# A change to a kernel

A Trainium2 kernel in raw Bass. Each change is traced through the code before it is run; then its result is given, and at the end why.

## The inputs

From the reference program:

~~~python
D_MODEL = 1024
BATCH = 1
SEQ = 128
DEPTH = 2
DEC_BATCH = 1
DEC_SEQ = 2048
PAST_LEN = 128
GRID_W = 64
D_MIX = D_MODEL
BRANCH_W = D_MIX // 4
Q_BLOCK = 128
ROPE_THETA = 10000.0
EPS = 1e-6
MLA_V = 64
MLA_HEADS = BRANCH_W // MLA_V
MLA_NOPE = 64
MLA_ROPE = 32
MLA_QK = MLA_NOPE + MLA_ROPE
MLA_Q_RANK = 192
MLA_KV_RANK = 128
MLA_W = MLA_HEADS * MLA_V
SSD_P = 64
SSD_HEADS = BRANCH_W // SSD_P
SSD_W = SSD_HEADS * SSD_P
SSD_GROUPS = 2
SSD_N = 64
SSD_CONV = 3
SSD_CHUNK = 128
SSD_CONV_CH = SSD_W + 2 * SSD_GROUPS * SSD_N
CF_W = BRANCH_W
CF_K = 31
GQA_HD = 64
GQA_HEADS = BRANCH_W // GQA_HD
GQA_KV_HEADS = 2
GQA_W = GQA_HEADS * GQA_HD
SPLITS = (MLA_Q_RANK, MLA_KV_RANK, MLA_ROPE, MLA_W,
          SSD_CONV_CH, 2 * SSD_HEADS, SSD_W,
          CF_W, CF_W, CF_W,
          GQA_W, GQA_KV_HEADS * GQA_HD, GQA_KV_HEADS * GQA_HD, GQA_W)
IN_W = sum(SPLITS)
kernel_name = 'hybrid_diffusion_mla_ssd_conformer_gqa'
~~~

The reference program's inputs, by name, type and shape:

~~~text
x_prompt: float32 [1, 128, 1024]
x_sample: float32 [1, 2048, 1024]
cache_mla_ckv: float32 [1, 2, 128, 128]
cache_mla_krope: float32 [1, 2, 128, 32]
cache_gqa_k: float32 [1, 2, 128, 2, 64]
cache_gqa_v: float32 [1, 2, 128, 2, 64]
state_ssd: float32 [1, 2, 2, 4, 64, 64]
c: float32 [1, 1024]
c_ctx: float32 [1024]
w_mod: float32 [2, 1024, 3072]
b_mod: float32 [2, 3072]
norm_g: float32 [2, 1024]
w_in: float32 [2, 1024, 2920]
w_out: float32 [2, 1024, 1024]
mla_q_norm_g: float32 [2, 192]
mla_w_uq: float32 [2, 192, 384]
mla_kv_norm_g: float32 [2, 128]
mla_w_ukv: float32 [2, 128, 512]
mla_q_head_g: float32 [2, 96]
mla_k_head_g: float32 [2, 96]
ssd_conv_w: float32 [2, 3, 512]
ssd_conv_b: float32 [2, 512]
ssd_dt_bias: float32 [2, 2, 4]
ssd_a_log: float32 [2, 2, 4]
ssd_d: float32 [2, 4]
ssd_norm_g: float32 [2, 256]
cf_conv_w: float32 [2, 31, 256]
cf_conv_b: float32 [2, 256]
cf_ln_g: float32 [2, 256]
cf_ln_b: float32 [2, 256]
gqa_q_g: float32 [2, 64]
gqa_k_g: float32 [2, 64]
~~~

## The kernel

This version passes the check below. Parts that the changes do not touch are left out, as marked.

~~~python
from contextlib import ExitStack
import numpy as np
import concourse.bass as bass
from concourse import mybir
F32 = mybir.dt.float32
F32R = mybir.dt.float32r
I32 = mybir.dt.int32
ALU = mybir.AluOpType
ACT = mybir.ActivationFunctionType
AX = mybir.AxisListType
P = 128
D = 1024
DC = D // P
DEPTH = 2
LAT = 2048
NLAT = LAT // P
NT = NLAT + 1
# ... lines 18 to 30 left out
KEYS = (NLAT + 1) * P
NMLA = 4
PART_LOADS = ((32, 80), (32, 16))
KW = 31
# ... lines 35 to 50 left out
START = 1
# ... lines 52 to 87 left out
class Banks:
    def __init__(self, nc, x, size):
        self.banks = [[x.enter_context(nc.semaphore(f"bank{b}_{i}")) for i in range(size[b])] for b in range(2)]
# ... lines 91 to 96 left out
    def name(self):
        self.named[self.turn] += 1
        return self.banks[self.turn][self.named[self.turn] - 1]
    def set_back(self, pool, both=False):
        for b in range(2):
            if both or b != self.turn:
                for sem in self.banks[b][:self.named[b]]:
                    pool.sem_clear(sem)
                    pool.sem_inc(sem, START)
class Scope:
    def __init__(self, nc, x, tag, banks=None):
        self.nc, self.x, self.tag, self.sems, self.banks = nc, x, tag, [], banks and banks.take()
    def sb(self, name, shape, dt=F32):
        return self.x.enter_context(self.nc.sbuf_tensor(f"{self.tag}_{name}", shape, dt))
    def ps(self, name, shape):
        return self.x.enter_context(self.nc.psum_tensor(f"{self.tag}_{name}", shape, F32))
    def sem(self, name):
        if self.banks:
            return self.banks.name()
# ... lines 116 to 122 left out
    def block(self):
        if not self.banks:
# ... lines 125 to 145 left out
def modulation_phase(nc, A, K, S, W):
    RING, NB = 4, 6
    with ExitStack() as x:
# ... lines 149 to 161 left out
        small, cond, tanhed, silued, rowed, turned, kept, spread, gated, dch = (
            s.sem(n) for n in ("small", "cond", "tanhed", "silued", "rowed", "turned", "kept", "spread", "gated", "dch"))
# ... lines 164 to 171 left out
        def _(sp):
            def load(i):
                sp.dma_start(w[i % RING][:, :], A["w_mod"][i // DC, (i % DC) * P:(i % DC + 1) * P, :]).then_inc(loaded[i % RING], 16)
            with nc.allow_non_contiguous_dma(reason="small vectors, channels on partitions"):
                sp.dma_start(cc[:, 0, :], A["c"][0].rearrange("(c p) -> p c", p=P)).then_inc(cond, 16)
                sp.dma_start(cc[:, 1, :], A["c_ctx"].rearrange("(c p) -> p c", p=P)).then_inc(cond, 16)
                for i in range(RING):
                    load(i)
# ... lines 180 to 184 left out
            for i in range(RING, DEPTH * DC):
                sp.wait_ge(used, i - RING + 1 + START)
                load(i)
            sp.wait_ge(zeroed, 1 + START)
            W.load_first(sp, A, 0)
            with nc.allow_non_contiguous_dma(reason="narrow zero columns"):
                for a, e in ((0, KW // 2), (KW // 2 + LAT, KW // 2 + YC_CTX), (KW // 2 + YC_CTX + P, S.GR.shape[-1])):
# ... lines 192 to 199 left out
        def _(pool):
            pool.memset(zeros[:, :], 0.0).then_inc(zeroed, 1)
            K.banks.set_back(pool, both=True)
        @block.tensor
        def _(pe):
            def turn(l):
# ... lines 206 to 212 left out
                mm.then_inc(turned, 1)
# ... lines 214 to 243 left out
        def _(dve):
# ... lines 245 to 251 left out
            for l in range(DEPTH):
# ... lines 253 to 259 left out
                dve.wait_ge(turned, l + 1 + START)
# ... lines 261 to 267 left out
                            step(ins)
                emit(ins, kept, dve, l + 1)
def halves(ap, b):
    q = ap.shape[-1] // 4
    return ap.rearrange("p h (a b q) -> p h a b q", a=2, b=2, q=q)[:, :, :, b, :]
HB = D // 2
GROUP = 2 * P
NGRP = LAT // GROUP
XC_CTX, YC_CTX = LAT + 1, LAT + KW // 2
CHANNELS = ((C_GL, 256), (C_V, 256), (B_XBC, 512))
GATES = ((A_G, 256), (B_Z, 256), (C_G, 256), (D_G, 256))
HEADS = ((A_Q, A_G - A_Q), (B_DT, NDT), (D_Q, D_G - D_Q))
def load_weight_rows(sp, A, l, parts, c, raw, loaded):
    at = 0
    for first, width in parts:
        sp.dma_start(raw[:, at:at + width], A["w_in"][l][c * P:(c + 1) * P, first:first + width]).then_inc(loaded, 16)
        at += width
class InputWeights:
    def __init__(self, nc, x, K, l):
        self.s = Scope(nc, x, f"w_in{l}")
        self.raw = [self.s.sb(f"raw{i}", [P, D]) for i in range(4)]
        self.loaded = K.w_loaded.sems[4 * l:4 * l + 4]
    def load_first(self, sp, A, l):
# ... lines 291 to 296 stand in the diff
class FirstHead:
    def __init__(self, nc, x, l):
        s = Scope(nc, x, f"first{l}")
        self.K1 = s.sb("K1", [P, KEYS], F32R)
        self.Q1 = s.sb("Q1", [P, LAT], F32R)
class OutputAhead:
    def __init__(self, nc, x, l, spare):
        s = Scope(nc, x, f"ahead{l}")
        self.hi, self.lo = s.sb("hi", [P, DC, D], F32R), s.sb("lo", [P, DC, D], F32R)
        self.ng, self.lg, self.lb = (s.sb(n, [P, 256]) for n in ("ng", "lg", "lb"))
        self.raw = [spare[1], spare[3]]
        self.G = [t[:, :] for t in self.raw]
        self.O = [t[:, 0:768] for t in (spare[0], spare[2])]
        self.C = [t[:, 768:D].rearrange("p (f t) -> p f t", f=2) for t in (spare[0], spare[2])]
def h_loads(sweep, n):
    return sweep * ((NT + 1) // 2 if n % 2 == 0 else NT // 2) + n // 2 + 1
def split_high(act, hi, raw, c, width, done):
    act.activation(hi[:, c, 0:width], raw[:, 0:width], ACT.Copy).then_inc(done, 1)
def split_low(dve, hi, lo, raw, c, width, done):
    dve.tensor_tensor(lo[:, c, 0:width], raw[:, 0:width], hi[:, c, 0:width].bitcast(F32), ALU.subtract).then_inc(done, 1)
def channels_phase(nc, A, K, S, l, xin, W):
    hi, lo, hi_next, lo_next = W.hi[0], W.lo[0], W.hi[1], W.lo[1]
    with ExitStack() as x:
# ... lines 320 to 326 stand in the diff
        TG = s.sb("TG", [P, 2, GROUP])
        pss, pv, pr, ptmp = (s.sb(n, [P, 1]) for n in ("pss", "pv", "pr", "ptmp"))
        cw = s.sb("cw", [P, 4, 3])
        cb = s.sb("cb", [P, 4])
# ... lines 331 to 337 stand in the diff
        md = [K.mod[:, l, 1 if m == CTX else 0, :] for m in range(NT)]
        def subs(g):
            return range(2 * g, min(2 * g + 2, NT))
        def width(g):
            return GROUP if g < NGRP else P + 2
        @block.sync
        def _(sp):
            def load_x(m):
                if m >= 2:
                    sp.wait_ge(q["turned"], m - 1 + START)
                sp.dma_start(xt[m % 2][:, :], xin[m * P:(m + 1) * P, :]).then_inc(q[f"x_loaded{m % 2}"], 16)
            load_x(0)
            load_x(1)
            with nc.allow_non_contiguous_dma(reason="taps, channels on partitions"):
                for f in range(4):
                    sp.dma_start(cw[:, f, :], A["ssd_conv_w"][l][:, f * P:(f + 1) * P].rearrange("k p -> p k")).then_inc(q["taps"], 16)
                sp.dma_start(cb[:, :], A["ssd_conv_b"][l].rearrange("(f p) -> p f", p=P)).then_inc(q["taps"], 16)
            def store_h(m):
                sp.wait_ge(q["lo_ready"], m + 1 + START)
                g, u = divmod(m, 2)
                for part, t in enumerate((hh, hl)):
                    sp.dma_start(S.HT[m, :, part, :], t[g % 2][:, u, :, :].rearrange("p c t -> p (c t)").bitcast(F32)).then_inc(q[f"h_stored{g % 2}"], 16)
            def prepared(g):
                for m in subs(g):
                    if m + 2 < NT:
                        load_x(m + 2)
                    store_h(m)
            load_x(2)
            for c in range(4, DC):
                sp.wait_ge(q["w_lo"], c - 3 + START)
                load_weight_rows(sp, A, l, CHANNELS, c, W.raw[c - 4], q[f"rest_loaded{c - 4}"])
                if c == 5:
                    load_x(3)
            for m in range(2):
                store_h(m)
            def store_x(g):
                sp.wait_ge(q["xc_ready"], g + 1 + START)
                sp.dma_start(S.XC[:, :, g * GROUP:g * GROUP + width(g)].rearrange("f p t -> p f t"),
                             XY[:, :, 0:width(g)]).then_inc(q["xc_stored"], 16)
            def load_next(c):
# ... lines 378 to 383 stand in the diff
                if g == 0:
                    sp.wait_ge(q["w_lo"], DC + START)
                if g < 4:
                    load_next(2 * g)
                    load_next(2 * g + 1)
                n = len(subs(g)) * P
                at = g * GROUP if g < NGRP else YC_CTX
                sp.wait_ge(q["g_ready"], g + 1 + START)
                sp.dma_start(S.GR[:, :, KW // 2 + at:KW // 2 + at + n].rearrange("f p t -> p f t"), TG[:, :, 0:n]).then_inc(q["g_stored"], 16)
# ... lines 393 to 398 stand in the diff
            sp.wait_ge(q["xc_stored"], 16 * (NGRP + 1) + START)
        @block.gpsimd
# ... lines 401 to 406 stand in the diff
                pe.wait_ge(q["xn_ready"], m + 1 + START)
                if m:
                    pe.wait_ge(q["hf_steps"], DC * m + START)
                for c in range(DC):
                    mm = pe.transpose(pT[:, c * P:(c + 1) * P], xt[m % 2][:, c * P:(c + 1) * P], K.ident[:, :])
                mm.then_inc(q["turned"], 1)
            def free(k):
                if k < 6:
                    return
                g, i = divmod(k - 6, 4)
                name, value = (("tanh_ready", g + 1), ("g_ready", g + 1), ("xb_ready", 2 * g + 1), ("xb_ready", 2 * g + 2))[i]
                pe.wait_ge(q[name], value + START)
            turn(0)
            turn(1)
            for g in range(NGRP + 1):
                n = len(subs(g))
                pe.wait_ge(q["lo_ready"], 2 * g + n + START)
                if g < NGRP:
                    turn(2 * g + 2)
                for i in range(4):
                    k = 4 * g + i
                    free(k)
                    out = bank[k % 6]
                    for f in range(2):
                        cols = slice((2 * i + f) * P, (2 * i + f + 1) * P)
                        for c in range(DC):
                            if g == 0 and i == 0 and f == 0:
                                pe.wait_ge(q["w_lo"], c + 1 + START)
                            H, L = hh[g % 2][:, 0:n, c, :], hl[g % 2][:, 0:n, c, :]
# ... lines 436 to 439 left out
                    mm.then_inc(q[("gl_done", "v_done", "xb_done", "xb_done")[i]], 1)
# ... lines 441 to 443 left out
        def _(act):
            def square(m):
                act.wait_ge(q[f"x_loaded{m % 2}"], 16 * (m // 2 + 1) + START)
                if m >= 2:
                    act.wait_ge(q["lo_ready"], m - 1 + START)
# ... lines 449 to 455 left out
            def evac(m):
                g, u = divmod(m, 2)
                act.wait_ge(q["turned"], m + 1 + START)
                if u == 0 and g >= 2:
                    act.wait_ge(q["xb_done"], 2 * g - 2 + START)
                    act.wait_ge(q[f"h_stored{g % 2}"], 64 * (g // 2) + START)
                if m >= 2:
                    act.wait_ge(q["lo_ready"], m - 1 + START)
                for c in range(DC):
                    act.activation(hf[m % 2][:, c * P:(c + 1) * P], pT[:, c * P:(c + 1) * P], ACT.Identity,
                                   scale=md[m][:, c:c + 1], bias=md[m][:, DC + c:DC + c + 1]).then_inc(q["hf_steps"], 1)
                act.wait_ge(q["hf_steps"], DC * (m + 1) + START)
                act.activation(hh[g % 2][:, u, :, :].rearrange("p c t -> p (c t)"), hf[m % 2][:, :], ACT.Copy).then_inc(q["hi_ready"], 1)
            def glu(g):
                n = len(subs(g)) * P
                act.wait_ge(q["gl_done"], g + 1 + START)
                act.wait_ge(q["g_stored"], 16 * g + START)
                act.activation(TG[:, :, 0:n], bank[4 * g % 6][:, :, 0:n], ACT.Tanh, scale=0.5).then_inc(q["tanh_ready"], 1)
            def history(g):
                old = XB[(g - 1) % 2]
                act.wait_ge(q["xb_ready"], 2 * g + START)
# ... lines 477 to 479 left out
            def evac_x(g, j):
                n = len(subs(g)) * P
                at = 2 if g < NGRP else 3
                act.wait_ge(q["xb_done"], 2 * g + j + 1 + START)
                if g >= 2 and j == 0:
                    act.wait_ge(q["xy_ready"], g - 1 + START)
                act.activation(XB[g % 2][:, 2 * j:2 * j + 2, at:at + n], bank[(4 * g + 2 + j) % 6][:, :, 0:n], ACT.Copy).then_inc(q["xb_ready"], 1)
# ... lines 487 to 495 left out
            for c in range(DC):
                act.wait_ge(W.loaded[c] if c < 4 else q[f"rest_loaded{c - 4}"], 16 * len(CHANNELS) + START)
                split_high(act, hi, W.raw[c % 4], c, D, q["w_hi"])
# ... lines 499 to 502 left out
            for g in range(NGRP + 1):
                first = 2 * g + 2
                if g < NGRP:
# ... lines 506 to 514 left out
                if 1 <= g <= 4:
                    for c in (2 * g - 2, 2 * g - 1):
                        act.wait_ge(q[f"next_loaded{c % 2}"], 16 * len(GATES) * (c // 2 + 1) + START)
                        split_high(act, hi_next, W.raw[c % 2], c, D, q["next_hi"])
                if g < NGRP and first + 1 < NT:
# ... lines 520 to 526 left out
            silu(NGRP)
        @block.vector
        def _(dve):
# ... lines 530 to 545 left out
            def low(m):
                g, u = divmod(m, 2)
                dve.wait_ge(q["hi_ready"], m + 1 + START)
                flat = [t[g % 2][:, u, :, :].rearrange("p c t -> p (c t)") for t in (hl, hh)]
                dve.tensor_tensor(flat[0], hf[m % 2][:, :], flat[1].bitcast(F32), ALU.subtract).then_inc(q["lo_ready"], 1)
            def glu(g):
                n = len(subs(g)) * P
                dve.wait_ge(q["tanh_ready"], g + 1 + START)
                dve.wait_ge(q["v_done"], g + 1 + START)
                dve.scalar_tensor_tensor(TG[:, :, 0:n], TG[:, :, 0:n], 1.0, bank[(4 * g + 1) % 6][:, :, 0:n],
                                         ALU.add, ALU.mult).then_inc(q["g_ready"], 1)
            def conv_x(g):
                X, w_ = XB[g % 2], width(g)
                dve.wait_ge(q["xb_ready"], 2 * g + 2 + START)
                dve.wait_ge(q["hist_ready" if g else "padded"], max(g, 1) + START)
                if g == NGRP:
# ... lines 562 to 587 left out
            dve.wait_ge(q["taps"], 16 * 5 + START)
            setup(dve.tensor_scalar(cw[:, :, :], cw[:, :, :], 0.5, None, ALU.mult))
            setup(dve.tensor_scalar(cb[:, :], cb[:, :], 0.5, None, ALU.mult))
            for c in range(DC):
                dve.wait_ge(q["w_hi"], c + 1 + START)
                split_low(dve, hi, lo, W.raw[c % 4], c, D, q["w_lo"])
# ... lines 594 to 596 left out
            for g in range(NGRP + 1):
                first = 2 * g + 2
                if g < NGRP:
                    if first + 1 < NT:
                        rms_scale(first + 1)
                    low(first)
                if g:
                    conv_x(g - 1)
                glu(g)
                if 1 <= g <= 4:
                    for c in (2 * g - 2, 2 * g - 1):
                        dve.wait_ge(q["next_hi"], c + 1 + START)
                        split_low(dve, hi_next, lo_next, W.raw[c % 2], c, D, q["next_lo"])
                if g:
                    conv_silu(g - 1)
                if g < NGRP and first + 1 < NT:
                    if first + 2 < NT:
                        rms_scale(first + 2)
                    low(first + 1)
            conv_x(NGRP)
            conv_silu(NGRP)
def gates_phase(nc, A, K, S, l, W):
    hi, lo, hi_next, lo_next = W.hi[1], W.lo[1], W.hi[0], W.lo[0]
    wide = sum(w for _, w in HEADS)
    ALL = YC_CTX + P
# ... lines 622 to 636 stand in the diff
        loads = lambda n: h_loads(2 * l, n)
# ... lines 638 to 647 stand in the diff
                if c >= 2:
                    sp.wait_ge(q["next_lo"], c - 1 + START)
                with nc.allow_non_contiguous_dma(reason="eight step columns"):
                    load_weight_rows(sp, A, l, HEADS, c, W.raw[c % 2], q[f"next_loaded{c % 2}"])
            load_next(0)
            load_next(1)
            def store_conv(i):
                sp.wait_ge(q["conv_ready"], i + 1 + START)
                sp.dma_start(S.YC[:, :, i * WIN:(i + 1) * WIN].rearrange("f p t -> p f t"), GY[:, :, :]).then_inc(q["conv_stored"], 16)
# ... lines 657 to 663 stand in the diff
            store_conv(1)
            sp.wait_ge(q["gt_stored0"], 16 * (NT + 1) // 2 + START)
            sp.wait_ge(q["gt_stored1"], 16 * NLAT // 2 + START)
# ... lines 667 to 678 stand in the diff
                pe.wait_ge(ht_loaded[n % 2], 16 * loads(n))
                for h in range(2):
                    k = 2 * n + h
                    if k >= 8:
                        pe.wait_ge(q["gt_ready"], k - 7 + START)
                    cols = slice(h * HB, (h + 1) * HB)
                    for c in range(DC):
                        H, L = ht[n % 2][:, 0, c, :], ht[n % 2][:, 1, c, :]
                        pe.matmul(b[k % 8][:, :], H, hi[:, c, cols], start=(c == 0), stop=False)
                        pe.matmul(b[k % 8][:, :], H, lo[:, c, cols], start=False, stop=False)
                        mm = pe.matmul(b[k % 8][:, :], L, hi[:, c, cols], start=False, stop=(c == DC - 1))
                    mm.then_inc(q["done"], 1)
        @block.scalar
        def _(act):
            for k in range(2 * NT):
                act.wait_ge(q["done"], k + 1 + START)
                if k >= 2:
                    act.wait_ge(q["gt_ready"], k - 1 + START)
                act.activation(TH[k % 2][:, :], b[k % 8][:, :], ACT.Tanh, scale=0.5).then_inc(q["tanh_ready"], 1)
                if k % 2 and 6 <= k < 6 + 2 * DC:
                    c = (k - 6) // 2
                    act.wait_ge(q[f"next_loaded{c % 2}"], 16 * len(HEADS) * (c // 2 + 1) + START)
                    split_high(act, hi_next, W.raw[c % 2], c, wide, q["next_hi"])
        @block.vector
# ... lines 703 to 709 stand in the diff
                    dve.wait_ge(q[f"win_loaded{i}"], 16 + START)
                    dve.wait_ge(q["conv_stored"], 16 * i + START)
                for f in range(2):
                    y = GY[:, f, :]
                    if k == 0:
                        conv(dve.tensor_scalar(y, win[i][:, f, 0:WIN], fw[:, f, 0:1], fb[:, f:f + 1], ALU.mult, ALU.add))
                        continue
                    final = k == KW - 1 and f == 1
                    if final:
                        conv.settle()
                    ins = dve.scalar_tensor_tensor(y, win[i][:, f, k:k + WIN], fw[:, f, k:k + 1], y, ALU.mult, ALU.add)
                    if final:
                        ins.then_inc(q["conv_ready"], 1)
# ... lines 723 to 729 stand in the diff
                    dve.wait_ge(q["tanh_ready"], k + 1 + START)
                    if h == 0 and n >= 2:
# ... lines 732 to 738 stand in the diff
                    if k % 2 and 6 <= k < 6 + 2 * DC:
                        c = (k - 6) // 2
                        dve.wait_ge(q["next_hi"], c + 1 + START)
                        split_low(dve, hi_next, lo_next, W.raw[c % 2], c, wide, q["next_lo"])
def heads_phase(nc, A, K, S, l, W):
    hi, lo = W.hi[0], W.lo[0]
    NE = A_G + NDT
    with ExitStack() as x:
        s = Scope(nc, x, f"head{l}", K.banks)
        wuq = s.sb("wuq", [QK, 2, 4 * QK])
        wukv = s.sb("wukv", [P, 4 * P])
        gq = s.sb("gq", [P, QR])
# ... lines 751 to 757 stand in the diff
        junk = [s.sb(f"junk{i}", [P, A_G]) for i in range(2)]
        ss, v, r, tmp = (s.sb(n, [P, 16]) for n in ("ss", "v", "r", "tmp"))
        krss = [s.sb(f"krss{i}", [P, 1]) for i in range(2)]
        ql = s.sb("ql", [P, QR])
        ck = s.sb("ck", [P, KVR])
        LT = s.sb("LT", [P, 3, P])
        qsq = s.sb("qsq", [P, 4, QK])
        KV = s.sb("KV", [P, 4, P])
        ksq = s.sb("ksq", [P, 4, NOPE])
        gsq = [s.sb(f"gsq{i}", [P, 6, HD]) for i in range(2)]
        QKt = s.sb("QKt", [P, 8, QK])
        GN = s.sb("GN", [P, 6, HD])
        GR = s.sb("GR", [P, 6, HD])
        t1 = s.sb("t1", [P, 6, HD])
        t2 = s.sb("t2", [P, 6, HD])
        m1 = s.sb("m1", [P, 8, ROPE])
        m2 = s.sb("m2", [P, 8, ROPE])
        QST = s.sb("QST", [QK, 2, 4, P], F32R)
        KST = s.sb("KST", [QK, 2, 4, P], F32R)
        GST = s.sb("GST", [P, 3, 2, P], F32R)
        bE, bD, bL, bU, bK, bQ, bR, bG = (s.ps(n, [P, 512]) for n in ("bE", "bD", "bL", "bU", "bK", "bQ", "bR", "bG"))
        names = ("small gains_loaded gains rp_loaded0 rp_loaded1 t0_done t3_done s1_done s2_done s3_done s5_done "
                 "e0_ready e3_ready lt_ready sq_ready qst_ready kst_ready gst_ready qlow_ready klow_ready glow_ready "
                 "norm_steps qlck_ready q_steps qk_ready qkr_ready g_steps gn_ready gr_ready "
                 "dt_stored0 dt_stored1 v3_stored0 v3_stored1 v_stored q_stored k_stored g_stored out_stored").split()
        q = {n: s.sem(n) for n in names}
        ht_loaded = K.ht_loaded
        loads = lambda n: h_loads(2 * l + 1, n)
        block = s.block()
        @block.sync
        def _(sp):
            def load_rope(n):
                sp.dma_start(rp[n % 2][:, :], A["rope"][n * P:(n + 1) * P, :]).then_inc(q[f"rp_loaded{n % 2}"], 16)
            with nc.allow_non_contiguous_dma(reason="broadcast gains"):
                sp.dma_start(wuq[:, :, :], A["mla_w_uq"][l].rearrange("(a p) n -> p a n", a=2)).then_inc(q["small"], 16)
                sp.dma_start(wukv[:, :], A["mla_w_ukv"][l]).then_inc(q["small"], 16)
                sp.dma_start(gq[:, :], A["mla_q_norm_g"][l].partition_broadcast(P)).then_inc(q["gains_loaded"], 16)
                sp.dma_start(gkv[:, :], A["mla_kv_norm_g"][l].partition_broadcast(P)).then_inc(q["gains_loaded"], 16)
                for i, (mla, gqa) in enumerate((("mla_q_head_g", "gqa_q_g"), ("mla_k_head_g", "gqa_k_g"))):
                    sp.dma_start(qkg[:, i, :], A[mla][l].partition_broadcast(P)).then_inc(q["gains_loaded"], 16)
                    sp.dma_start(gg[:, i, :], A[gqa][l].partition_broadcast(P)).then_inc(q["gains_loaded"], 16)
            load_rope(0)
            load_rope(1)
            for n in range(NT + 2):
                if n < NT:
                    rows = slice(n * P, (n + 1) * P)
                    sp.wait_ge(q["e0_ready"], n + 1 + START)
                    sp.dma_start(S.DT[rows, :], E0[n % 2][:, A_G:NE]).then_inc(q[f"dt_stored{n % 2}"], 16)
                if 1 <= n <= NT:
                    sp.wait_ge(q["sq_ready"], n + START)
                    sp.dma_start(S.V[0:4, :, n, :].rearrange("h p d -> p h d"), KV[:, :, NOPE:P]).then_inc(q["v_stored"], 16)
                if n < NT:
                    sp.wait_ge(q["e3_ready"], n + 1 + START)
                    for o in range(2):
# ... lines 812 to 816 left out
                if n >= 2:
# ... lines 818 to 824 left out
                                 KST[:, :, :, :].rearrange("r s h t -> r (s h) t").bitcast(F32)).then_inc(q["k_stored"], 16)
                    sp.wait_ge(q["glow_ready"], m + 1 + START)
                    for o in range(2):
                        part = slice(o * HD, (o + 1) * HD)
                        sp.dma_start(S.QG[o, :, :, :, tok].rearrange("k s r t -> r (k s) t"),
                                     GST[part, 0:2, :, :].rearrange("r k s t -> r (k s) t").bitcast(F32)).then_inc(q["g_stored"], 16)
                        sp.dma_start(S.KG[o, :, :, key].rearrange("s r t -> r s t"),
                                     GST[part, 2, :, :].bitcast(F32)).then_inc(q["g_stored"], 16)
                if n == CTX:
                    sp.dma_start(A["new_mla_krope"][0, l], E0[n % 2][:, A_R:A_R + ROPE]).then_inc(q["out_stored"], 16)
                    sp.dma_start(A["new_gqa_v"][0, l], E3[n % 2][:, 6:8, :]).then_inc(q["out_stored"], 16)
                    sp.wait_ge(q["qlck_ready"], n + 1 + START)
                    sp.dma_start(A["new_mla_ckv"][0, l], ck[:, :]).then_inc(q["out_stored"], 16)
                if n == NT:
                    sp.wait_ge(q["gn_ready"], NT + START)
                    sp.dma_start(A["new_gqa_k"][0, l], GN[:, 4:6, :]).then_inc(q["out_stored"], 16)
            sp.wait_ge(q["dt_stored0"], 16 * (NT + 1) // 2 + START)
            sp.wait_ge(q["dt_stored1"], 16 * NLAT // 2 + START)
            sp.wait_ge(q["v3_stored0"], 32 * (NT + 1) // 2 + START)
            sp.wait_ge(q["v3_stored1"], 32 * NLAT // 2 + START)
            for name, per in (("v_stored", 16), ("q_stored", 16), ("k_stored", 16), ("g_stored", 64)):
                sp.wait_ge(q[name], per * NT + START)
# ... lines 847 to 858 stand in the diff
                for c in range(DC):
                    H, L = ht[n % 2][:, 0, c, :], ht[n % 2][:, 1, c, :]
                    pe.matmul(out, H, hi[:, c, a:e], start=(c == 0), stop=False)
                    pe.matmul(out, H, lo[:, c, a:e], start=False, stop=False)
                    mm = pe.matmul(out, L, hi[:, c, a:e], start=False, stop=(c == DC - 1))
                return mm
            for n in range(NT + 2):
                if n < NT:
                    pe.wait_ge(ht_loaded[n % 2], 16 * loads(n))
                    pe.wait_ge(q["e0_ready"], n + START)
                    project(n, bE[:, 0:NE], 0, NE).then_inc(q["t0_done"], 1)
                if 1 <= n <= NT:
                    pe.wait_ge(q["small"], 32 + START)
                    pe.wait_ge(q["lt_ready"], n + START)
                    pe.wait_ge(q["qk_ready"], n - 1 + START)
                    pe.wait_ge(q["sq_ready"], n - 1 + START)
                    for a in range(2):
                        pe.matmul(bU[:, 0:4 * QK], LT[0:QK, a, :], wuq[:, a, :], start=(a == 0), stop=(a == 1))
                    pe.matmul(bK[:, :], LT[:, 2, :], wukv[:, :], start=True, stop=True).then_inc(q["s2_done"], 1)
                if n >= 2:
                    pe.wait_ge(q["qkr_ready"], n - 1 + START)
                    pe.wait_ge(q["klow_ready"], n - 2 + START)
# ... lines 881 to 889 left out
                if n < NT:
                    pe.wait_ge(q["e3_ready"], n + START)
                    project(n, bD[:, :], NE, NE + 512).then_inc(q["t3_done"], 1)
# ... lines 893 to 898 left out
        def _(act):
            def square(out, src, n, total):
                return act.activation(out, src, ACT.Square, scale=float(n) ** -0.5, accum_out=total)
            for n in range(NT + 2):
# ... lines 903 to 919 left out
                if n >= 2:
# ... lines 921 to 926 left out
                    act.wait_ge(q["g_stored"], 64 * (n - 2) + START)
                    act.activation(GST[:, :, 0, :], bG[:, 0:3 * P].rearrange("p (k t) -> p k t", k=3), ACT.Copy).then_inc(q["gst_ready"], 1)
                if n < NT:
                    act.wait_ge(q["t3_done"], n + 1 + START)
# ... lines 931 to 1018 left out
    before = [g for g in range(h % 2, h + 1, 2)]
    return l * 2 * (first + rest) + sum(first if g < NMLA else rest for g in before)
def scan_phase(nc, A, K, S, l, F, spare):
# ... lines 1022 to 1025 left out
    BACK = [CTX] + list(range(NLAT - 1, -1, -1))
    FWD = [CTX] + list(range(NLAT))
    PIECES = [(1537, NT * P + 2), (1025, 1537), (513, 1025), (1, 513)]
    with ExitStack() as x:
        s = Scope(nc, x, f"scan{l}", K.banks)
# ... lines 1031 to 1035 left out
        SB = s.sb("SB", [P, NLAT, W4])
# ... lines 1037 to 1061 left out
        names = ("small skip_loaded zeroed s_loaded z_loaded x_loaded0 x_loaded1 x_loaded2 x_loaded3 t_ready u_ready ln_ready "
                 "init_turned init_ready da_ready sums_done factors_ready weights_ready turned xt_ready xd_ready "
# ... lines 1064 to 1083 left out
        def _(sp):
            with nc.allow_non_contiguous_dma(reason="narrow rows"):
# ... lines 1086 to 1096 left out
            for i in range(1, 4):
                a, b = PIECES[i]
                sp.dma_start(X[:, :, a:b], S.XC[:, :, a:b].rearrange("f p t -> p f t")).then_inc(q[f"x_loaded{i}"], 16)
                if i == 1:
                    with nc.allow_non_contiguous_dma(reason="broadcast gain"):
# ... lines 1102 to 1132 left out
        def _(pool):
# ... lines 1134 to 1139 left out
            K.banks.set_back(pool)
# ... lines 1141 to 1144 left out
        def _(pe):
            def turn(i):
# ... lines 1147 to 1153 left out
                mm.then_inc(q["turned"], 1)
# ... lines 1155 to 1212 left out
            for i in range(NLAT):
# ... lines 1214 to 1230 left out
            pe.wait_ge(q["bs_ready"], NLAT - 1 + START)
# ... lines 1232 to 1239 left out
            pe.wait_ge(q["bs_ready"], NLAT + START)
# ... lines 1241 to 1250 left out
        def _(act):
# ... lines 1252 to 1256 left out
            def copy(i):
                act.wait_ge(q["turned"], i + 1 + START)
# ... lines 1259 to 1326 left out
        def _(dve):
# ... lines 1328 to 1347 left out
            emit(dve.tensor_copy(SB[:, NLAT - 1, :], pY[:, W4:2 * W4]), q["init_ready"], dve, 2)
# ... lines 1349 to 1357 left out
            def update(new, old, decay, made_, done):
                for h in range(4):
                    ins = dve.scalar_tensor_tensor(diagonal(new, h), diagonal(old, h), decay[h // 2 * HD:h // 2 * HD + HD, h:h + 1],
                                                   diagonal(made_, h), ALU.mult, ALU.add)
                    if h == 3:
                        ins.then_inc(done, 1)
            def first_state(new, made_, done):
# ... lines 1365 to 1367 left out
                ins.then_inc(done, 1)
# ... lines 1369 to 1388 left out
            for i in range(NLAT):
                n = BACK[i]
                if i + 1 < NLAT:
# ... lines 1392 to 1403 left out
            def weigh(k):
                n = FWD[k]
                if k == 0:
                    dve.wait_ge(q["xt_ready"], NT + START)
                    dve.wait_ge(q["bst_done"], NLAT + START)
# ... lines 1409 to 1411 left out
            def masks(k):
                dve.wait_ge(q["scores_done"], k + 1 + START)
                banks = pG[:, :].rearrange("p (g c) -> p g c", g=2)[:, :, 0:P]
                dve.tensor_tensor(G[:, :, :, :], banks.unsqueeze(1).broadcast_to([P, 2, 2, P]),
# ... lines 1416 to 1454 left out
def attention_phase(nc, A, K, S, l, F, O, spare):
    NKT = NLAT + 1
# ... lines 1457 to 1467 left out
    with ExitStack() as x:
        s = Scope(nc, x, f"attn{l}", K.banks)
# ... lines 1470 to 1492 left out
        names = ("v_loaded0 v_loaded1 zeroed ones ones_set st_done exp_done pv_done acc_done "
                 "p1_done red_done negm_ready mrow_done mrow_ready ot_copied den_done rden_ready turned o_ready "
# ... lines 1495 to 1497 left out
        def loads(h, part):
            return head_loads(l, h, part)
        @block.sync
        def _(sp):
# ... lines 1502 to 1516 left out
            with nc.allow_non_contiguous_dma(reason="broadcast gains"):
# ... lines 1518 to 1561 left out
        def _(pool):
            def load(h):
                par, (a, b) = h % 2, K.qk_loaded[h % 2]
                if is_mla(h):
                    khi, klo, qhi, qlo = S.KM[0, h], S.KM[1, h], S.QM[0, h], S.QM[1, h]
                    if h:
                        pool.dma_start(K1[par][0:QK, :], khi[:, 0:KEYS]).then_inc(a, 16)
                        pool.dma_start(Q1[par][0:QK, :], qhi[:, 0:LAT]).then_inc(a, 16)
                    pool.dma_start(K2[par][0:QK, :], klo[:, 0:KEYS]).then_inc(b, 16)
                    pool.dma_start(Q2[par][0:QK, :], qlo[:, 0:LAT]).then_inc(b, 16)
                else:
                    o, pair = h % 2, (h - NMLA) // 2
                    khi, klo, qhi, qlo = S.KG[pair, 0], S.KG[pair, 1], S.QG[o, pair, 0], S.QG[o, pair, 1]
                    keys, toks = slice(0, KEYS), slice(0, LAT)
                    for half in range(2):
                        pool.dma_start(K1[par][half * HD:(half + 1) * HD, :], khi[:, keys]).then_inc(a, 16)
                    pool.dma_start(Q1[par][0:HD, :], qhi[:, toks]).then_inc(a, 16)
                    pool.dma_start(Q2[par][HD:P, :], qhi[:, toks]).then_inc(a, 16)
                    pool.dma_start(Q1[par][HD:P, :], qlo[:, toks]).then_inc(a, 16)
                    pool.dma_start(K2[par][HD:P, :], klo[:, keys]).then_inc(b, 16)
            zero, summed, ones = Chain(pool, q["zeroed"]), Chain(pool, q["c_summed"]), Chain(pool, q["ones"])
            load(0)
# ... lines 1584 to 1586 left out
            load(1)
            K.banks.set_back(pool)
# ... lines 1589 to 1592 left out
            for h in range(2, NH):
# ... lines 1594 to 1597 left out
                load(h)
        @block.tensor
        def _(pe):
# ... lines 1601 to 1664 left out
            def turn(B):
# ... lines 1666 to 1669 left out
                mm.then_inc(q["turned"], 1)
# ... lines 1671 to 1694 left out
            pe.wait_ge(K.qk_loaded[0][0], loads(0, 0))
# ... lines 1696 to 1698 left out
            pe.wait_ge(K.qk_loaded[0][1], loads(0, 1))
            pe.wait_ge(q["ones"], 2 + START)
            for B in range(NSB):
# ... lines 1702 to 1706 left out
                if b == PER - 1 and not last:
                    for part in range(2):
                        pe.wait_ge(K.qk_loaded[(h + 1) % 2][part], loads(h + 1, part))
# ... lines 1710 to 1743 left out
        def _(act):
# ... lines 1745 to 1757 left out
            def copy_ot(B):
                act.wait_ge(q["pv_done"], (B + 1) * NKT + START)
                if B:
                    act.wait_ge(q["turned"], B + START)
                act.activation(OTs[:, :], OT[:, :], ACT.Copy).then_inc(q["ot_copied"], 1)
            def output(B, half):
                act.wait_ge(q["turned"], B + 1 + START)
# ... lines 1765 to 1875 left out
def output_phase(nc, A, K, S, l, xin, xout, ahead, W):
    with ExitStack() as x:
        s = Scope(nc, x, f"out{l}", K.banks)
# ... lines 1879 to 1899 left out
        pg_ready, lo_ready = s.sem("pg_ready"), s.sem("lo_ready")
# ... lines 1901 to 1907 left out
        def walk(eng, body):
            for n in range(2):
                body(n, n, 0, True, True)
            with eng.Fori(0, NLAT // 2 - 2) as j:
                for u in range(2):
                    body(j * 2 + (u + 2), u, j + 1, True, True)
            body(NLAT - 2, 0, NLAT // 2 - 1, True, True)
            body(NLAT - 1, 1, NLAT // 2 - 1, True, False)
            body(CTX, 0, NLAT // 2, False, False)
        @block.sync
        def _(sp):
            def load(n, par):
                rows = bass.ds(n * P, P)
                sp.dma_start(C[par][:, :, :], S.YC[:, :, bass.ds(YC_CTX if is_ctx(n) else n * P, P)].rearrange("f p t -> p f t")).then_inc(loaded[par], 16)
                sp.dma_start(O[par][:, :], S.O[rows, :]).then_inc(loaded[par], 16)
                sp.dma_start(G[par][:, :], S.G[rows, :]).then_inc(loaded[par], 16)
# ... lines 1924 to 1926 left out
            load(2, 0)
            load(3, 1)
            for k in range(2):
                sp.dma_start(gate[:, k, :], S.GATE[2 * l + k, :, :]).then_inc(gains, 16)
            def load_later(n, par):
                sp.wait_ge(og_ready, n - 1 + START)
                sp.wait_ge(pg_ready, 2 * n - 2 + START)
                load(n, par)
# ... lines 1935 to 1944 left out
            if W is not None:
                W.load_first(sp, A, l + 1)
            with sp.Fori(0, NLAT // 2 - 3) as j:
                for u in range(2):
                    body(j * 2 + (u + 2), u, True, True)
            body(NLAT - 4, 0, True, True)
            body(CTX - 3, 1, True, True)
            body(NLAT - 2, 0, False, True)
            body(NLAT - 1, 1, False, True)
            body(CTX, 0, False, False)
            sp.wait_ge(stored[0], 16 * (NT + 1) // 2 + START)
            sp.wait_ge(stored[1], 16 * NLAT // 2 + START)
        @block.tensor
        def _(pe):
            def turn_conv(n, par, cnt):
                pe.wait_ge(loaded[par], cnt * 48 + START)
                pe.wait_ge(lo_ready, (0 if isinstance(n, int) and n < 2 else n - 1) + START)
# ... lines 1962 to 1970 left out
            def body(n, par, cnt, turn_next=True, conv_next=True):
                pe.wait_ge(lo_ready, n + 1 + START)
# ... lines 1973 to 1989 left out
            with pe.Fori(0, NLAT // 2 - 2) as j:
                for u in range(2):
                    body(j * 2 + (u + 2), u, j + 1)
            body(NLAT - 2, 0, NLAT // 2 - 1)
            body(NLAT - 1, 1, NLAT // 2 - 1, True, False)
            body(CTX, 0, NLAT // 2, False, False)
# ... lines 1996 to 2011 left out
        def _(dve):
# ... lines 2013 to 2037 left out
            def low(n, par):
                dve.wait_ge(ot_ready, n + 1 + START)
                emit(dve.tensor_tensor(oTl[par][:, :, :].rearrange("p c t -> p (c t)"), pT[par][:, :],
                                       oTh[par][:, :, :].rearrange("p c t -> p (c t)").bitcast(F32), ALU.subtract),
                     lo_ready, dve, n + 1)
# ... lines 2043 to 2058 left out
        def _(pool):
# ... lines 2060 to 2069 left out
            def body(n, par, j, more, ahead):
                if ahead:
                    gates(n + 2, par, j + 1)
                if isinstance(n, int) and n == 1:
                    K.banks.set_back(pool)
            walk(pool, body)
INPUTS = {
# ... lines 2077 to 2084 left out
    "cf_conv_w": (DEPTH, KW, 256), "cf_conv_b": (DEPTH, 256), "cf_ln_g": (DEPTH, 256),
# ... lines 2086 to 2092 left out
class Scratch:
    def __init__(self, nc):
# ... lines 2095 to 2103 left out
        self.HT = dram("HT", NT, P, 2, DC * P)
        self.GATE = dram("GATE", 2 * DEPTH, P, D)
        self.XC = dram("XC", 4, P, NT * P + 2)
        self.GR = dram("GR", 2, P, YC_CTX + P + 1 + KW - 1)
# ... lines 2108 to 2110 left out
class Persistent:
    def __init__(self, nc, x):
        def sb(name, shape):
            return x.enter_context(nc.sbuf_tensor(name, shape, F32))
# ... lines 2115 to 2119 left out
        self.banks = Banks(nc, x, BANK)
# ... lines 2121 to 2123 left out
        self.ht_loaded = [x.enter_context(nc.semaphore(f"ht_loaded{i}")) for i in range(2)]
        self.qk_loaded = [[x.enter_context(nc.semaphore(f"qk_loaded{i}{part}")) for part in "ab"] for i in range(2)]
def build(nc, A):
    S = Scratch(nc)
    with ExitStack() as x:
        K = Persistent(nc, x)
# ... lines 2130 to 2132 left out
        W = InputWeights(nc, weights, K, 0)
        modulation_phase(nc, A, K, S, W)
        for l in range(DEPTH):
            xin = A["x"] if l == 0 else S.X1
            xout = A["y"] if l == DEPTH - 1 else S.X1
            with ExitStack() as second:
                W.add_parts(second)
                channels_phase(nc, A, K, S, l, xin, W)
                gates_phase(nc, A, K, S, l, W)
            heads_phase(nc, A, K, S, l, W)
            weights.close()
            W = InputWeights(nc, weights, K, l + 1)
            with ExitStack() as first:
                F = FirstHead(nc, first, l)
                scan_phase(nc, A, K, S, l, F, W.raw)
                with ExitStack() as ahead:
                    O = OutputAhead(nc, ahead, l, W.raw)
                    attention_phase(nc, A, K, S, l, F, O, W.raw)
                    output_phase(nc, A, K, S, l, xin, xout, O, W if l + 1 < DEPTH else None)
# ... lines 2152 to 2159 left out
    A, feeds = {}, {}
    for n, shape in INPUTS.items():
        A[n] = nc.dram_tensor(f"in_{n}", shape, F32, kind="ExternalInput").ap()
        feeds[f"in_{n}"] = np.ascontiguousarray(arrays[n])
    for n, shape in OUTPUTS.items():
        A[n] = nc.dram_tensor(f"out_{n}", shape, F32, kind="ExternalOutput").ap()
# ... lines 2166 to 2169 left out
~~~

## The check

Each version is built for the chip and then run in the instruction-level simulator with its race detector on. The run must end, and the outputs must be finite and agree with the reference within bounds. A version can fail by a data race, a semaphore race, a deadlock, NaN or inf, wrong values, a read of memory that it has not written, or a refusal by the build. The simulator fills memory that was never written with NaN and refuses most reads of bytes that still belong to an earlier tile.

## Change 1, to the kernel above

~~~diff
--- before.py
+++ after.py
@@ -291,6 +291,8 @@
         for c in range(4):
             load_weight_rows(sp, A, l, CHANNELS, c, self.raw[c], self.loaded[c])
     def add_parts(self, second):
+        self.turned = [self.s.sb(f"turned{i}", [P, 2, DC, P], F32R) for i in range(2)]
+        self.fw, self.fb = self.s.sb("fw", [P, 2, KW]), self.s.sb("fb", [P, 2])
         self.hi, self.lo = [self.s.sb("hi0", [P, DC, D], F32R)], [self.s.sb("lo0", [P, DC, D], F32R)]
         for name, parts in (("hi1", self.hi), ("lo1", self.lo)):
             parts.append(second.enter_context(self.s.nc.sbuf_tensor(f"{self.s.tag}_{name}", [P, DC, D], F32R)))
@@ -320,7 +322,7 @@
         s = Scope(nc, x, f"chan{l}", K.banks)
         xt = [s.sb(f"xt{i}", [P, D]) for i in range(2)]
         hf = [s.sb(f"hf{i}", [P, D]) for i in range(2)]
-        hh = [s.sb(f"hh{i}", [P, 2, DC, P], F32R) for i in range(2)]
+        hh = W.turned
         hl = [s.sb(f"hl{i}", [P, 2, DC, P], F32R) for i in range(2)]
         XB = [s.sb(f"XB{i}", [P, 4, 2 + GROUP]) for i in range(2)]
         XY, XH = (W.raw[i][:, :].rearrange("p (f t) -> p f t", f=4) for i in (2, 3))
@@ -331,7 +333,7 @@
         pT = s.ps("pT", [P, D])
         bank = [s.ps(f"b{i}", [P, 2, GROUP]) for i in range(6)]
         names = ("x_loaded0 x_loaded1 taps rest_loaded0 rest_loaded1 rest_loaded2 rest_loaded3 next_loaded0 next_loaded1 next_hi next_lo w_hi w_lo ss_ready rms_steps r_ready xn_ready turned "
-                 "hf_steps hi_ready lo_ready h_stored0 h_stored1 gl_done v_done xb_done tanh_ready g_ready g_stored xb_ready "
+                 "fw_loaded hf_steps hi_ready lo_ready h_stored0 h_stored1 gl_done v_done xb_done tanh_ready g_ready g_stored xb_ready "
                  "padded hist_ready setup conv_steps xy_ready xh_ready xc_ready xc_stored").split()
         q = {n: s.sem(n) for n in names}
         block = s.block()
@@ -378,6 +380,10 @@
                 if c >= 2:
                     sp.wait_ge(q["next_lo"], c - 1 + START)
                 load_weight_rows(sp, A, l, GATES, c, W.raw[c % 2], q[f"next_loaded{c % 2}"])
+            with nc.allow_non_contiguous_dma(reason="taps, channels on partitions"):
+                for f in range(2):
+                    sp.dma_start(W.fw[:, f, :], A["cf_conv_w"][l][:, f * P:(f + 1) * P].rearrange("k p -> p k")).then_inc(q["fw_loaded"], 16)
+                sp.dma_start(W.fb[:, :], A["cf_conv_b"][l].rearrange("(f p) -> p f", p=P)).then_inc(q["fw_loaded"], 16)
             for g in range(NGRP + 1):
                 if g < NGRP:
                     prepared(g + 1)
@@ -393,6 +399,7 @@
                 if g:
                     store_x(g - 1)
             store_x(NGRP)
+            sp.wait_ge(q["fw_loaded"], 48 + START)
             sp.wait_ge(q["h_stored0"], 32 * (NGRP + 1) + START)
             sp.wait_ge(q["h_stored1"], 32 * NGRP + START)
             sp.wait_ge(q["g_stored"], 16 * (NGRP + 1) + START)
@@ -401,6 +408,10 @@
         def _(pool):
             pool.memset(XB[0][:, :, 0:2], 0.0).then_inc(q["padded"], 1)
             K.banks.set_back(pool)
+            pool.wait_ge(q["xb_done"], 2 * NGRP + START)
+            pool.wait_ge(q["h_stored0"], 64 + START)
+            pool.wait_ge(q["h_stored1"], 32 * NGRP + START)
+            pool.dma_start(hh[1][:, :, :, :].rearrange("p s c t -> p s (c t)"), S.HT[0, :, :, :]).then_inc(K.ht_loaded[0], 16)
         @block.tensor
         def _(pe):
             def turn(m):
@@ -622,15 +633,14 @@
     WIN = ALL // 2 + ALL % 2
     with ExitStack() as x:
         s = Scope(nc, x, f"gate{l}", K.banks)
-        ht = [s.sb(f"ht{i}", [P, 2, DC, P], F32R) for i in range(2)]
+        ht = [W.turned[1], W.turned[0]]
         TH = [s.sb(f"TH{i}", [P, HB]) for i in range(2)]
         GT = [s.sb(f"GT{i}", [P, D]) for i in range(2)]
         win = [s.sb(f"win{i}", [P, 2, WIN + KW - 1]) for i in range(2)]
         GY = s.sb("GY", [P, 2, WIN])
-        fw = s.sb("fw", [P, 2, KW])
-        fb = s.sb("fb", [P, 2])
+        fw, fb = W.fw, W.fb
         b = [s.ps(f"b{i}", [P, HB]) for i in range(8)]
-        names = ("win_loaded0 win_loaded1 taps next_loaded0 next_loaded1 next_hi next_lo done tanh_ready gt_ready "
+        names = ("win_loaded0 win_loaded1 next_loaded0 next_loaded1 next_hi next_lo done tanh_ready gt_ready "
                  "gt_stored0 gt_stored1 setup conv_steps conv_ready conv_stored").split()
         q = {n: s.sem(n) for n in names}
         ht_loaded = K.ht_loaded
@@ -638,10 +648,6 @@
         block = s.block()
         @block.sync
         def _(sp):
-            with nc.allow_non_contiguous_dma(reason="taps, channels on partitions"):
-                for f in range(2):
-                    sp.dma_start(fw[:, f, :], A["cf_conv_w"][l][:, f * P:(f + 1) * P].rearrange("k p -> p k")).then_inc(q["taps"], 16)
-                sp.dma_start(fb[:, :], A["cf_conv_b"][l].rearrange("(f p) -> p f", p=P)).then_inc(q["taps"], 16)
             for i in range(2):
                 sp.dma_start(win[i][:, :, :], S.GR[:, :, i * WIN:i * WIN + WIN + KW - 1].rearrange("f p t -> p f t")).then_inc(q[f"win_loaded{i}"], 16)
             def load_next(c):
@@ -657,7 +663,7 @@
             for n in range(NT):
                 sp.wait_ge(q["gt_ready"], 2 * n + 2 + START)
                 sp.dma_start(S.G[n * P:(n + 1) * P, :], GT[n % 2][:, :]).then_inc(q[f"gt_stored{n % 2}"], 16)
-                if n == NLAT // 2:
+                if n == NLAT // 2 - 1:
                     store_conv(0)
                 if 3 <= n < 3 + DC - 2:
                     load_next(n - 1)
@@ -667,12 +673,13 @@
             sp.wait_ge(q["conv_stored"], 32 + START)
         @block.gpsimd
         def _(pool):
-            for n in range(NT):
-                if n >= 2:
-                    pool.wait_ge(q["done"], 2 * (n - 1) + START)
-                pool.dma_start(ht[n % 2][:, :, :, :].rearrange("p s c t -> p s (c t)"), S.HT[n, :, :, :]).then_inc(ht_loaded[n % 2], 16)
-                if n == 1:
-                    K.banks.set_back(pool)
+            def load(tile, m):
+                pool.dma_start(tile[:, :, :, :].rearrange("p s c t -> p s (c t)"), S.HT[m, :, :, :]).then_inc(ht_loaded[m % 2], 16)
+            load(ht[1], 1)
+            K.banks.set_back(pool)
+            for n in range(2, NT + 2):
+                pool.wait_ge(q["done"], 2 * (n - 1) + START)
+                load(ht[n % 2], n % NT)
         @block.tensor
         def _(pe):
             for n in range(NT):
@@ -703,7 +710,6 @@
         def _(dve):
             setup = Chain(dve, q["setup"])
             conv = Lagged(dve, q["conv_steps"])
-            dve.wait_ge(q["taps"], 16 * 3 + START)
             setup(dve.tensor_scalar(fw[:, :, :], fw[:, :, :], 0.5, None, ALU.mult))
             def tap(i, k):
                 if k == 0:
@@ -723,7 +729,9 @@
                     else:
                         conv(ins)
             taps = [(i, k) for i in range(2) for k in range(KW)]
-            done = 0
+            done = 2
+            for i, t in taps[:done]:
+                tap(i, t)
             for n in range(NT):
                 for h in range(2):
                     k = 2 * n + h
@@ -732,7 +740,7 @@
                         dve.wait_ge(q[f"gt_stored{n % 2}"], 16 * (n // 2) + START)
                     dve.scalar_tensor_tensor(GT[n % 2][:, h * HB:(h + 1) * HB], TH[k % 2][:, :], 1.0, b[k % 8][:, :],
                                              ALU.add, ALU.mult).then_inc(q["gt_ready"], 1)
-                    upto = len(taps) * (k + 1) // (2 * NT)
+                    upto = min(len(taps), 2 + len(taps) * (k + 1) // (2 * NT - 1))
                     for i, t in taps[done:upto]:
                         tap(i, t)
                     done = upto
@@ -751,7 +759,7 @@
         gkv = s.sb("gkv", [P, KVR])
         qkg = s.sb("qkg", [P, 2, QK])
         gg = s.sb("gg", [P, 2, HD])
-        ht = [s.sb(f"ht{i}", [P, 2, DC, P], F32R) for i in range(2)]
+        ht = W.turned
         rp = [s.sb(f"rp{i}", [P, RT]) for i in range(2)]
         E0 = [s.sb(f"E0{i}", [P, NE]) for i in range(2)]
         E3 = [s.sb(f"E3{i}", [P, 8, HD]) for i in range(2)]
@@ -847,12 +855,10 @@
             sp.wait_ge(q["out_stored"], 64 + START)
         @block.gpsimd
         def _(pool):
-            for n in range(NT):
-                if n >= 2:
-                    pool.wait_ge(q["t3_done"], n - 1 + START)
+            K.banks.set_back(pool)
+            for n in range(2, NT):
+                pool.wait_ge(q["t3_done"], n - 1 + START)
                 pool.dma_start(ht[n % 2][:, :, :, :].rearrange("p s c t -> p s (c t)"), S.HT[n, :, :, :]).then_inc(ht_loaded[n % 2], 16)
-                if n == 1:
-                    K.banks.set_back(pool)
         @block.tensor
         def _(pe):
             def project(n, out, a, e):
~~~

### Trace

1. The hunks in order.
 - `add_parts`: new `turned0/1` ([P,2,DC,P] F32R, 8 KiB a partition each), `fw`, `fb` in W's scope.
 - channels: `hh = W.turned`; new name `fw_loaded`; three tap DMAs; a closing wait of 48.
 - channels Pool: three waits, then a load of `S.HT[0]` into `hh[1]`, +16 on `K.ht_loaded[0]`.
 - gates: `ht = [W.turned[1], W.turned[0]]`; `fw, fb` from W; `taps` and its DMAs and wait gone.
 - gates SP: `store_conv(0)` at n = 7 instead of 8.
 - gates Pool: `load(ht[1], 1)`, then n = 2..18 with `m = n % NT`.
 - gates DVE: `done = 2` taps up front, new `upto`.
 - heads: `ht = W.turned`; Pool loads only n = 2..16, `set_back` first.

2. Tiles. In channels, group g uses `hh[g % 2]`; the last group is g = 8, in `hh[0]`, so `hh[1]` is last used by g = 7. In gates `ht[0]` is turned[1], holding HT[0] from the channels load. `ht[1]` is turned[0], loaded with HT[1]. At n = 17, `load(ht[1], 0)` puts HT[0] in turned[0]; at n = 18, `load(ht[0], 1)` puts HT[1] in turned[1]. Heads read `ht[0]` = turned[0] for token tile 0 and `ht[1]` = turned[1] for tile 1. The placement is right.

3. Does the early load in channels overwrite live data? PE posts `xb_done` twice per group, so 2 * 8 = 16 covers groups 0..7; the other matmuls of group 7 come earlier on the same queue, and the Trainium skill's TensorE page says matmuls complete in program order. `h_stored1` at 32 * 8 = 256 is the whole of groups 1, 3, 5, 7 (64 each). DVE's `low` reads of `hh[1]` precede `lo_ready`, on which `store_h` waits. The source HT[0] belongs to group 0, covered by `h_stored0` at 64. Could group 2's stores help meet that 64? `evac` for g = 2 itself waits `h_stored0` at 64 before writing, and the stores follow `lo_ready`; the order holds.

4. Counts on `ht_loaded`. `h_loads` with NT = 17 gives 9 even and 8 odd loads a sweep. Sweep 0, even: one in channels plus m = 2, 4, ..., 16, so 9; odd: m = 1, ..., 15, so 8. The prefetches make 10 and 9. Heads ask `h_loads(1, 0)` = 9 + 1 = 10 and `h_loads(1, 1)` = 8 + 1 = 9. The totals agree, and layer 1 starts from 18 and 16.

5. Totals are not enough: which increments may be in flight together on one semaphore? The old rule was that load n + 2 waits `done` at 2(n + 1), so body n has finished, and body n began only after load n's full count. Two loads of equal parity were never in flight together. First new trip, n = 2: waits 2, body 0 done, and body 0 waited 16 on `ht_loaded[0]`. Middle trip, n = 9: waits 16, bodies 0..7 done, and body 7 waited load 7 on `ht_loaded[1]`. Both are ordered.

6. Trip n = 16: waits `done` 30 (bodies 0..14), issues HT[16] into `ht[0]`, incrementing `ht_loaded[0]` from 128 to 144. Trip n = 17: waits `done` 32, that is bodies 0..15. Its semaphore is `ht_loaded[m % 2]` with m = 0, so `ht_loaded[0]` once more, although its tile is `ht[1]`. Has anything established that load 16 landed? Body 15 waited `ht_loaded[1]` only, at 16 * 8 = 128. PE waits `ht_loaded[0]` for load 16 only at body 16, which follows body 15 with no gate on Pool. Nothing else on Pool waits for load 16.

7. So load 16 and the prefetch of tile 0 can both be in flight, both incrementing `ht_loaded[0]`, while PE sits at `pe.wait_ge(ht_loaded[0], 144)`. Increments of the prefetch can supply part of the last 16. Both are on Pool's queue; does that order them? The DMA page of the Trainium skill says that engines finish independently, and that a wait may pass early when a second DMA in flight shares the semaphore. PE could then read `ht[0]` before HT[16] is whole. The wait can be met by different increments: this is a race on the semaphore, present in both layers.

8. Trip n = 18: m = 1, `ht_loaded[1]`, tile `ht[0]`; `done` 34 means body 16 finished. Load 15 was awaited by body 15, so this one is ordered. Heads n = 2 waits `t3_done` 1, after PE saw 160; ordered as well.

9. Taps. `fw` and `fb` are written in channels under W's names, and SP waits 48 = 3 * 16 before that block ends. Gates scales `fw` by 0.5 once; each layer reloads it. The removed `taps` wait is covered, the block's closing lines being left out.

10. Can the moved `store_conv(0)` deadlock? Tap index 30 posts `conv_ready` 1, and index 31 waits `conv_stored` 16. At k = 14, `upto` = 2 + 62 * 15 // 33 = 30; at k = 15 it is 32. `gt_ready` 16 is posted at k = 15 before those taps, SP at n = 7 waits exactly 16, stores GT, then the conv half. SP's earlier `load_next(5)` at n = 6 needs `next_lo` 4, reached at k = 13. No cycle. By k = 32 `upto` is min(62, 64) = 62, so every tap runs.

11. Space: channels trades `hh` for `turned`, gates and heads trade `ht`; growth is about 256 bytes for `fw` and `fb` outside gates. Channels names one semaphore more (39); BANK is left out, so no verdict is drawn from it.

12. Weighing: placement, counts, taps and store order hold. The fault is step 7: two unordered DMAs on `ht_loaded[0]` around the wait for 144, visible to a detector on every schedule because no edge separates them. Early reading of `ht[0]` would be its consequence. The forecast is a semaphore race, with some chance that the detector treats loads of one queue as ordered.

Verdict before the run: it fails with a semaphore race (chance of passing: 13 in 100).

### Result

The version failed with a semaphore race.

~~~text
SemaphoreRace: Pool (I-4481) increments semaphore 220:ht_loaded0 from 144 to 160 and is not ordered after PE (I-5295)'s wait for it >= 144, which can be met by Pool (I-4479) (incremented it to 144) and also by this update: on hardware the wait may pass after either.
~~~

## Trying a fix

Step 7 found it: I-4479 is trip n = 16's load of HT[16], raising `ht_loaded0` to 144, I-4481 is trip 17's prefetch of HT[0], raising it to 160, and I-5295 is body 16's wait. Trip 17 has to follow load 16's full count.

~~~diff
--- before.py
+++ after.py
@@ -680,4 +680,6 @@
             for n in range(2, NT + 2):
                 pool.wait_ge(q["done"], 2 * (n - 1) + START)
+                if n == NT:
+                    pool.wait_ge(ht_loaded[(NT - 1) % 2], 16 * loads(NT - 1))
                 load(ht[n % 2], n % NT)
         @block.tensor
~~~

Pool now issues the prefetch of HT[0] only after load 16's full count: 144 in layer 0, 16 * 27 = 432 in layer 1. The increment to 160 then follows every increment that PE's wait counts. Load 16 is already issued, so Pool cannot deadlock on it, and no tile or semaphore is added. Trip 18 is ordered through bodies 15 and 16. The remaining risk is a later fault that this race hid. Chance of passing: 88 in 100.

The patched version passed the check.

The run confirms that the added Pool wait closes the reported race in the simulator's check; the patched version was not run on a chip. The patch cures the fault. It gives up having load 16 and the prefetch of HT[0] in flight together. "Trip 17 has to follow load 16's full count" holds only while both raise `ht_loaded[0]`. No hunk was tested alone.

## Why change 1 failed

By the checker's rule, an increment that a wait did not count but that could help to meet it must be ordered after the wait or after the increments that it counted. Before the change, `done` vouched for the preceding load on the same semaphore, and the heads loads began in a separate block.

A chip would be exposed too (not run): by the DMA page of the Trainium skill, PE could read `ht[0]` before HT[16] has landed.

The trace in hindsight. The forecast of a semaphore race was right, and steps 6 and 7 decided it.

Step 12's doubt about the detector and loads on one queue is settled: the checker does not treat the two loads' increments of `ht_loaded[0]` as ordered. Step 9 leaned on left-out closing lines for the taps, and step 11 left BANK open. The tap and semaphore-name lines stand unchanged in the patched version, so its pass answers both for the simulator. "Present in both layers" follows from the shared code, though the message names one pair.

To carry over. When a prefetch wraps past the end of a loop with an odd trip count, check whether its semaphore is still chosen by the same index as its tile. Whether or not it is, matching totals do not show that the next DMA on that semaphore is ordered after the wait for the preceding one, or after the increments that this wait counts; one of the two orders is enough.
